# Staging of the DRAM-held operands (`ab`, `s4`) for the final down-projection: fetch and hi/lo split interleaved with the first pass of products

A Trainium2 kernel in Tile, reviewed for correctness before it was run.

## The reference

~~~python
import jax, jax.numpy as jnp
from jax import lax
import numpy as np
D_MODEL = 1024
BATCH = 1
SEQ = 512
DEPTH = 2
RW_HEADS = 8
RW_HEAD_DIM = 64
RW_WIDTH = RW_HEADS * RW_HEAD_DIM
RW_DECAY_RANK = 64
RW_ICLR_RANK = 64
RW_GATE_RANK = 128
RW_COLS = 3 * RW_WIDTH + RW_DECAY_RANK + RW_ICLR_RANK + RW_GATE_RANK
RW_GN_EPS = 64e-5
RET_HEADS = 4
RET_QK_DIM = 64
RET_V_DIM = 128
RET_QK_WIDTH = RET_HEADS * RET_QK_DIM
RET_V_WIDTH = RET_HEADS * RET_V_DIM
RET_COLS = 2 * RET_QK_WIDTH + 2 * RET_V_WIDTH
RET_CHUNK = 128
ROPE_BASE = 10000.0
SG_GROUPS = 4
SG_CHUNK = 128
SG_WIDTH = 512
SG_GROUP_DIM = SG_WIDTH // SG_GROUPS
SG_COLS = 2 * SG_WIDTH
N_BRANCH = 3
BRANCH_WIDTH = 512
GATE_COLS = N_BRANCH * D_MODEL
IN_COLS = RW_COLS + RET_COLS + SG_COLS + GATE_COLS
D_FF = 2816
CONV_WIDTH = 3
EPS = 1e-6
kernel_name = "hybrid_rwkv7_retention_sgu_gated_merge"
def rmsnorm(x, g):
    xf = x.astype(jnp.float32)
    y = xf * lax.rsqrt(jnp.mean(xf * xf, axis=-1, keepdims=True) + EPS) * g.astype(jnp.float32)
    return y.astype(x.dtype)
def rwkv7_scan(r, w, k, v, kk, a):
    B, S, H, N = r.shape
    def step(state, inp):
        r_t, w_t, k_t, v_t, kk_t, a_t = inp
        sa = jnp.einsum('bhvk,bhk->bhv', state, -kk_t)
        state = (state * w_t[:, :, None, :]
                 + sa[..., None] * (kk_t * a_t)[:, :, None, :]
                 + v_t[..., None] * k_t[:, :, None, :])
        y = jnp.einsum('bhvk,bhk->bhv', state, r_t)
        return state, y
    xs = tuple(jnp.moveaxis(t.astype(jnp.float32), 1, 0) for t in (r, w, k, v, kk, a))
    s0 = jnp.zeros((B, H, N, N), jnp.float32)
    _, ys = lax.scan(step, s0, xs)
    return jnp.moveaxis(ys, 0, 1)
def rwkv7_branch(p, mu, w0, w_up, a0, a_up, g_up, k_k, k_a, r_k, lnx_g, lnx_b):
    B, S, _ = p.shape
    p_prev = jnp.pad(p, ((0, 0), (1, 0), (0, 0)))[:, :S]
    p = p + mu * (p_prev - p)
    cuts = [RW_WIDTH, 2 * RW_WIDTH, 3 * RW_WIDTH, 3 * RW_WIDTH + RW_DECAY_RANK,
            3 * RW_WIDTH + RW_DECAY_RANK + RW_ICLR_RANK]
    r, k, v, wd, ad, gd = jnp.split(p, cuts, axis=-1)
    w = -jax.nn.softplus(-(w0 + jnp.tanh(wd) @ w_up)) - 0.5
    decay = jnp.exp(-jnp.exp(w.astype(jnp.float32)))
    a = jax.nn.sigmoid(a0 + ad @ a_up)
    g = jax.nn.sigmoid(gd) @ g_up
    kk = (k * k_k).astype(jnp.float32)
    k = k * (1.0 + (a - 1.0) * k_a)
    def heads(t):
        return t.reshape(B, S, RW_HEADS, RW_HEAD_DIM)
    r, k, v, decay, a, kk = map(heads, (r, k, v, decay, a, kk))
    kk = kk / jnp.maximum(jnp.sqrt(jnp.sum(kk * kk, axis=-1, keepdims=True)), 1e-12)
    y = rwkv7_scan(r, decay, k, v, kk, a)
    mean = jnp.mean(y, axis=-1, keepdims=True)
    var = jnp.mean(jnp.square(y - mean), axis=-1, keepdims=True)
    y = (y - mean) * lax.rsqrt(var + RW_GN_EPS) * lnx_g + lnx_b
    y = y + jnp.sum(r * k * r_k, axis=-1, keepdims=True) * v
    return (y.reshape(B, S, RW_WIDTH) * g).astype(p.dtype)
def rotary(t, cos, sin):
    t1, t2 = jnp.split(t, 2, axis=-1)
    c = cos[None, :, None, :]
    s = sin[None, :, None, :]
    return jnp.concatenate([t1 * c - t2 * s, t2 * c + t1 * s], axis=-1)
def retention_branch(p, cos, sin):
    B, S, _ = p.shape
    nC = S // RET_CHUNK
    q, k, v, g = jnp.split(p, [RET_QK_WIDTH, 2 * RET_QK_WIDTH, 2 * RET_QK_WIDTH + RET_V_WIDTH], axis=-1)
    q = rotary(q.reshape(B, S, RET_HEADS, RET_QK_DIM), cos, sin)
    k = rotary(k.reshape(B, S, RET_HEADS, RET_QK_DIM), cos, sin) * (RET_QK_DIM ** -0.5)
    v = v.reshape(B, S, RET_HEADS, RET_V_DIM)
    def chunks(t):
        return t.reshape(B, nC, RET_CHUNK, RET_HEADS, t.shape[-1]).transpose(0, 3, 1, 2, 4)
    qc, kc, vc = chunks(q), chunks(k), chunks(v)
    log_gamma = jnp.log(1.0 - 2.0 ** (-5.0 - jnp.arange(RET_HEADS, dtype=jnp.float32)))
    pos = jnp.arange(RET_CHUNK, dtype=jnp.float32)
    diff = pos[:, None] - pos[None, :]
    decay_in = jnp.where(diff[None] >= 0,
                         jnp.exp(jnp.maximum(diff, 0.0)[None] * log_gamma[:, None, None]), 0.0)
    scores = jnp.einsum('bhnid,bhnjd->bhnij', qc, kc) * decay_in[:, None]
    inner = jnp.einsum('bhnij,bhnje->bhnie', scores, vc)
    k_dec = jnp.exp((RET_CHUNK - 1.0 - pos)[None] * log_gamma[:, None])
    kv = jnp.einsum('bhnjd,bhnje,hj->nbhde', kc, vc, k_dec).astype(jnp.float32)
    chunk_decay = jnp.exp(RET_CHUNK * log_gamma)[None, :, None, None]
    def step(R, kv_n):
        return R * chunk_decay + kv_n, R
    _, R_prev = lax.scan(step, jnp.zeros((B, RET_HEADS, RET_QK_DIM, RET_V_DIM), jnp.float32), kv)
    q_dec = jnp.exp((pos + 1.0)[None] * log_gamma[:, None])
    cross = jnp.einsum('bhnid,nbhde,hi->bhnie', qc, R_prev, q_dec)
    y = (inner + cross).transpose(0, 2, 3, 1, 4).reshape(B, S, RET_HEADS, RET_V_DIM)
    y = y * lax.rsqrt(jnp.mean(y * y, axis=-1, keepdims=True) + EPS)
    return (y.reshape(B, S, RET_V_WIDTH) * jax.nn.silu(g)).astype(p.dtype)
def sgu_branch(p, ln_g, ln_b, w_s, b_s):
    B, S, _ = p.shape
    nC = S // SG_CHUNK
    z = jax.nn.gelu(p, approximate=False)
    u, v = jnp.split(z, 2, axis=-1)
    vf = v.astype(jnp.float32)
    mean = jnp.mean(vf, axis=-1, keepdims=True)
    var = jnp.mean(jnp.square(vf - mean), axis=-1, keepdims=True)
    v = ((vf - mean) * lax.rsqrt(var + EPS) * ln_g + ln_b).astype(p.dtype)
    vc = v.reshape(B, nC, SG_CHUNK, SG_GROUPS, SG_GROUP_DIM)
    causal = jnp.tril(jnp.ones((SG_CHUNK, SG_CHUNK), dtype=bool))
    w = jnp.where(causal[None], w_s, 0.0)
    mixed = jnp.einsum('gij,bnjgd->bnigd', w, vc) + b_s.T[:, :, None]
    return u * mixed.reshape(B, S, SG_WIDTH)
def conv_ffn(h, w_up, conv_w, conv_b, w_down):
    S = h.shape[1]
    u = h @ w_up
    up = jnp.pad(u, ((0, 0), (CONV_WIDTH - 1, 0), (0, 0)))
    c = conv_b
    for j in range(CONV_WIDTH):
        c = c + conv_w[j] * up[:, j:j + S]
    gate, val = jnp.split(c, 2, axis=-1)
    return (jax.nn.silu(gate) * val) @ w_down
def _normal(k, shape, scale):
    return scale * jax.random.normal(k, shape, jnp.float32)
def setup_inputs(seed: int = 0) -> dict:
    key = jax.random.key(seed)
    ks = jax.random.split(key, 32)
    L = DEPTH
    f32 = jnp.float32
    return {
        "x": jax.random.normal(ks[0], (BATCH, SEQ, D_MODEL), f32),
        "norm1_g": 1.0 + _normal(ks[1], (L, D_MODEL), 0.05),
        "w_in": _normal(ks[2], (L, D_MODEL, IN_COLS), D_MODEL ** -0.5),
        "rw_mu": jax.random.uniform(ks[3], (L, RW_COLS), f32),
        "rw_w0": jax.random.uniform(ks[4], (L, RW_WIDTH), f32, -6.0, 1.0),
        "rw_w_up": _normal(ks[5], (L, RW_DECAY_RANK, RW_WIDTH), 0.1 * RW_DECAY_RANK ** -0.5),
        "rw_a0": _normal(ks[6], (L, RW_WIDTH), 0.1),
        "rw_a_up": _normal(ks[7], (L, RW_ICLR_RANK, RW_WIDTH), 0.3 * RW_ICLR_RANK ** -0.5),
        "rw_g_up": _normal(ks[8], (L, RW_GATE_RANK, RW_WIDTH), RW_GATE_RANK ** -0.5),
        "rw_k_k": 0.85 + _normal(ks[9], (L, RW_WIDTH), 0.05),
        "rw_k_a": 1.0 + _normal(ks[10], (L, RW_WIDTH), 0.05),
        "rw_r_k": _normal(ks[11], (L, RW_HEADS, RW_HEAD_DIM), 0.1),
        "rw_lnx_g": 1.0 + _normal(ks[12], (L, RW_HEADS, RW_HEAD_DIM), 0.05),
        "rw_lnx_b": _normal(ks[13], (L, RW_HEADS, RW_HEAD_DIM), 0.02),
        "sg_ln_g": 1.0 + _normal(ks[14], (L, SG_WIDTH), 0.05),
        "sg_ln_b": _normal(ks[15], (L, SG_WIDTH), 0.02),
        "sg_w_s": _normal(ks[16], (L, SG_GROUPS, SG_CHUNK, SG_CHUNK), SG_CHUNK ** -0.5),
        "sg_b": 1.0 + _normal(ks[17], (L, SG_GROUPS, SG_CHUNK), 0.1),
        "w_branch": _normal(ks[18], (L, N_BRANCH, BRANCH_WIDTH, D_MODEL), BRANCH_WIDTH ** -0.5),
        "w_out": _normal(ks[19], (L, D_MODEL, D_MODEL), 0.5 * D_MODEL ** -0.5),
        "norm2_g": 1.0 + _normal(ks[20], (L, D_MODEL), 0.05),
        "ffn_w_up": _normal(ks[21], (L, D_MODEL, 2 * D_FF), D_MODEL ** -0.5),
        "ffn_conv_w": _normal(ks[22], (L, CONV_WIDTH, 2 * D_FF), CONV_WIDTH ** -0.5),
        "ffn_conv_b": _normal(ks[23], (L, 2 * D_FF), 0.02),
        "ffn_w_down": _normal(ks[24], (L, D_FF, D_MODEL), 0.5 * D_FF ** -0.5),
        "final_g": 1.0 + _normal(ks[25], (D_MODEL,), 0.05),
    }
def reference(x, norm1_g, w_in, rw_mu, rw_w0, rw_w_up, rw_a0, rw_a_up, rw_g_up, rw_k_k, rw_k_a,
              rw_r_k, rw_lnx_g, rw_lnx_b, sg_ln_g, sg_ln_b, sg_w_s, sg_b, w_branch, w_out,
              norm2_g, ffn_w_up, ffn_conv_w, ffn_conv_b, ffn_w_down, final_g):
    B, S, _ = x.shape
    inv_freq = 1.0 / (ROPE_BASE ** jnp.linspace(0.0, 1.0, RET_QK_DIM // 2, dtype=jnp.float32))
    ang = jnp.arange(S, dtype=jnp.float32)[:, None] * inv_freq[None, :]
    cos, sin = jnp.cos(ang), jnp.sin(ang)
    in_cuts = [RW_COLS, RW_COLS + RET_COLS, RW_COLS + RET_COLS + SG_COLS]
    for l in range(DEPTH):
        h = rmsnorm(x, norm1_g[l])
        p = h @ w_in[l]
        p_rw, p_ret, p_sg, gate_logits = jnp.split(p, in_cuts, axis=-1)
        y_rw = rwkv7_branch(p_rw, rw_mu[l], rw_w0[l], rw_w_up[l], rw_a0[l], rw_a_up[l], rw_g_up[l],
                            rw_k_k[l], rw_k_a[l], rw_r_k[l], rw_lnx_g[l], rw_lnx_b[l])
        y_ret = retention_branch(p_ret, cos, sin)
        y_sg = sgu_branch(p_sg, sg_ln_g[l], sg_ln_b[l], sg_w_s[l], sg_b[l])
        branches = jnp.stack([y_rw, y_ret, y_sg], axis=2)
        proj = jnp.einsum('bsgc,gcd->bsgd', branches, w_branch[l])
        gates = jax.nn.sigmoid(gate_logits.reshape(B, S, N_BRANCH, D_MODEL))
        x = x + jnp.sum(gates * proj, axis=2) @ w_out[l]
        x = x + conv_ffn(rmsnorm(x, norm2_g[l]), ffn_w_up[l], ffn_conv_w[l], ffn_conv_b[l], ffn_w_down[l])
    return rmsnorm(x, final_g)
_drawn_inputs = setup_inputs
def setup_inputs(seed=0):
    import zlib
    import numpy as np
    out = dict(_drawn_inputs(seed))
    spreads = {}
    factors = {'rw_w_up': 8.0,
     'rw_a0': 6.153,
     'rw_k_k': 6.454,
     'rw_k_a': 5.313,
     'rw_lnx_g': 5.555,
     'rw_lnx_b': 8.0,
     'sg_ln_g': 6.454,
     'sg_ln_b': 24.82,
     'ffn_conv_b': 4.939,
     'sg_b': 3.161,
     'norm2_g': 2.828}
    for name, (base, spread) in spreads.items():
        noise = np.random.default_rng([zlib.crc32(name.encode()), seed]).standard_normal(out[name].shape)
        drawn = base * np.exp(spread * noise) if base else spread * noise
        out[name] = __import__('jax').numpy.asarray(drawn.astype(out[name].dtype))
    for name, factor in factors.items():
        out[name] = (out[name] * factor).astype(out[name].dtype)
    return out
~~~

## The kernel before

This version passed the check below.

Parts that the change does not touch are left out, as marked.

~~~python
import math
from contextlib import ExitStack, nullcontext, suppress
import numpy as np
import concourse.bass as bass
from concourse import mybir
F32 = mybir.dt.float32
F32R = mybir.dt.float32r
AF = mybir.ActivationFunctionType
ALU = mybir.AluOpType
AX = mybir.AxisListType
ADD, SUB, MUL, POW, MAX = ALU.add, ALU.subtract, ALU.mult, ALU.pow, ALU.max
L = 2
D = 1024
S = 512
NC = 4
NFF = 22
DFF = 2816
RWC, RETC, SGC = 1792, 1536, 1024
NU, NR, NFP = 31, 16, 39
FILL = (36, 2, 1)
KEPT = 6
PRE = {(0, "f", 2): 0, (0, "f", 4): 1, (0, "f", 6): 2, (0, "f", 8): 3, (0, "d", 0): 4, (0, "d", 1): 5, (0, "d", 2): 6, (0, "d", 3): 7,
       (0, "d", 4): 8, (0, "d", 5): 9, (0, "d", 6): 10}
SEQ = "0 H 0 S 0 U S U S 0 S 0 0 S 2 2 Y 0 0 2 1 2 1 2 1 2 1 2 1 2 1 1 1"
NRAW = 3
AHEAD = {None: 2, "p": 4, "r": 3, "f": 3, "u": 5, "q": 4}
DEEP = 6
EXP_HALF = math.exp(-0.5)
PC = {}
# ... lines 30 to 34 left out
NPC = _o
CC = {}
# ... lines 37 to 40 left out
NCC = _o
class Emit:
    def __init__(self, ctx, tc, a, plan=None):
# ... lines 44 to 47 left out
        tp = lambda n, b, **k: ctx.enter_context(tc.tile_pool(name=n, bufs=b, **k))
# ... lines 49 to 60 left out
    def u(self, shape=(128, 512), dt=F32, n="u"):
        return self.up.tile(list(shape), dt, name=self.nm(n), tag="u")
    def acc(self, shape=(128, 512)):
        return self.pa.tile(list(shape), F32, name=self.nm("acc"), tag="acc")
    def sm(self, shape=(128, 512)):
        return self.ps.tile(list(shape), F32, name=self.nm("sm"), tag="sm")
    def small(self, shape, n="s", bufs=None):
        kw = {} if bufs is None else {"bufs": bufs}
        return self.sp.tile(list(shape), F32, name=self.nm(n), tag=n, **kw)
    def rw(self, shape, n, bufs):
        return self.rwp.tile(list(shape), F32, name=self.nm(n), tag=n, bufs=bufs)
    def r(self, shape=(128, 512), dt=F32, n="r"):
        return self.rg.tile(list(shape), dt, name=self.nm(n), tag="r")
# ... lines 74 to 96 left out
    def load(self, u):
        name, l, i, c0, n, _ = u
        raw = self.u(n="wr") if u[5] == "q" and self.nraw % 2 else self.wp.tile([128, 512], F32, name=self.nm("wr"), tag="wr", bufs=NRAW)
# ... lines 100 to 104 left out
    def part(self, u):
        raw, n, pool = self.raws.pop(0), u[4], u[5]
        self.turn = (self.turn + 1) % 5 if pool in ("p", "q") else 4
        if pool is None or self.turn < 3:
            hi, lo = [self.wp.tile([128, 512], F32R, name=self.nm(t), tag=t, bufs=3) for t in ("wh", "wl")]
# ... lines 110 to 115 left out
        self.npart += 1
    def split(self, src, al=None):
        al = al or self.u
        hi, lo = al(dt=F32R, n="hi"), al(dt=F32R, n="lo")
        self.nc.scalar.copy(hi, src)
        self.nc.vector.tensor_tensor(lo, src, hi, op=SUB)
        return hi, lo
    def mm3(self, ps, w, x, start, stop, **kw):
        (wh, wl), (xh, xl) = w, x
# ... lines 125 to 134 left out
    def matFg(self, ps, w, xs):
        K = len(xs)
        for k0 in range(0, K, 4):
            nk = min(4, K - k0)
            hi, lo = self.unit(*w[:3], w[3] + k0 * 128, nk * 128)
            for j in range(nk):
                k = k0 + j
                sl = slice(j * 128, j * 128 + 128)
                self.mm3(ps, (hi[:, sl], lo[:, sl]), xs[k], k == 0, k == K - 1)
            yield
    def colF(self, l, idx):
# ... lines 146 to 168 left out
    def norm_z(self, st, xj, gname):
        g = self.p(gname, len(st["z"]))
        hi, lo = self.u(dt=F32R, n="hi"), self.u(dt=F32R, n="lo")
        self.kept(self.nc.scalar.activation(hi, xj, AF.Copy, scale=g))
        self.kept(self.nc.vector.scalar_tensor_tensor(lo, xj, g, hi, op0=MUL, op1=SUB))
        st["z"].append((hi, lo))
    def norm_sq(self, st, xj):
        sq = self.u(n="sq")
# ... lines 177 to 185 left out
    def trip(self, t, q):
        d = self.dp.tile([128, 512], F32, name=self.nm("tr"))
        q.dma_start(d, t)
        return d
    def presum(self, l, stage, m):
        if self.pre:
            q, b = self.pre.pop()
            V = self.nc.vector
            V.tensor_tensor(b[3], b[3], b[1], op=SUB)
            V.tensor_tensor(b[1], b[1], b[0], op=SUB)
            V.tensor_tensor(b[0], b[0], b[3], op=ADD)
            V.tensor_tensor(b[2], b[2], b[0], op=SUB)
            for p, t in zip((7, 5, 6, 4), (b[3], b[1], b[0], b[2])):
                self.tsum[q, p] = self.dp.tile([128, 512], F32, name=self.nm("ts"))
                self.nc.gpsimd.dma_start(self.tsum[q, p], t)
        q = PRE.get((l, stage, m))
        if q is not None:
            b = self.fpre.pop(0) if stage == "f" else [self.u(n="pre") for _ in range(4)]
            for i, t in enumerate(b):
                self.nc.gpsimd.dma_start(t, self.a["wdt"][0, 2 * q + i // 2][:, i % 2 * 512:i % 2 * 512 + 512])
            self.pre.append((q, b))
    def norm_new(self):
        return {"z": [], "acc": None}
    def norm_stats(self, st):
# ... lines 210 to 215 left out
        self.rsT = self.small((128, 4), "rs")
        nc.gpsimd.tensor_tensor(self.rsT, ms, self.c("mhalf")[:, 0:4], op=POW)
    def norm_rows(self):
        pb = self.sm()
        for c in range(NC):
            self.tc.keep_in_program_order(self.nc.tensor.transpose(pb[:, c * 128:c * 128 + 128], self.rsT[:, c:c + 1].to_broadcast([128, 128]), self.c("ident")))
        self.rsF = self.small((128, 512), "rsF", bufs=1)
        self.nc.scalar.copy(self.rsF, pb)
    def norm_bcast(self, st, cols):
        nc, po = self.nc, self.tc.keep_in_program_order
        hi, lo = st["sq"]
        pb = self.sm()
        po(nc.tensor.matmul(pb, self.ones, lo, start=True, stop=False))
        po(nc.tensor.matmul(pb, self.ones, hi, start=False, stop=True))
        rms = self.u(n="rms")
        nc.scalar.activation(rms, pb, AF.Sqrt, scale=1.0 / D, bias=self.c("eps"))
# ... lines 232 to 235 left out
        if cols:
# ... lines 237 to 239 left out
            for b in range(4):
                nc.gpsimd.tensor_copy(self.rsT[32 * b:32 * b + 32, :], t[32 * b:32 * b + 32, :, b, 0])
    def firstF(self, l, ids, st, at):
        self.h = st["z"]
# ... lines 244 to 246 left out
        for i, g in enumerate(gs + gs):
            if i == at[0]:
                if len(at) > 1:
                    self.norm_stats(st)
                else:
                    self.norm_bcast(st, l and ids[0] == 12)
            if i == at[-1] and len(at) > 1:
                self.norm_rows()
            next(g)
        self.pin = False
        return pss
    def c(self, n):
        i = list(CC).index(n)
        end = list(CC.values())[i + 1] if i + 1 < len(CC) else NCC
        return self.con[:, CC[n]:end]
    def p(self, n, j):
        return self.pc[:, PC[n] + j:PC[n] + j + 1]
    def run(self):
        nc, tc, a, V = self.nc, self.tc, self.a, self.nc.vector
        self.con = self.cp.tile([128, NCC], F32, name="con")
        self.pre, self.tsum = [], {}
        self.rst = self.cp.tile([128, 512], F32, name="rst")
        self.bonesR = self.cp.tile([128, 128], F32R, name="bonesR")
        self.ones = self.cp.tile([128, 128], F32R, name="ones")
# ... lines 271 to 274 left out
        self.pc = self.sp.tile([128, 64], F32, name="g1", tag="g1", bufs=1)
        st = self.norm_new()
        xs = [self.u(n="x") for _ in range(8)]
        self.keep = True
        with tc.high_priority():
            tc.keep_in_program_order(nc.scalar.dma_start(self.pc[:, 0:8], a["pcols"][0][:, PC["n1"]:PC["n1"] + 8]))
            for j in range(8):
                tc.keep_in_program_order((nc.scalar if j in (1, 3) else nc.sync).dma_start(xs[j], a["xT"][:, j, :]))
                if self.plan and j in (0, 2, 3):
                    self.load(self.plan[self.nraw])
        tc.keep_in_program_order(nc.scalar.copy(self.small((128, 1), "ms"), self.rst[:, 0:1]))
        tc.keep_in_program_order(nc.scalar.copy(self.ones, self.rst[:, 0:128]))
        for step in "z0 w z1 z2 z3 w w z4 z5 w z6 z7 w s0 s1 s2 w s3 s4 s5 s6 s7".split():
            if step == "w":
                if self.plan:
                    if self.nraw == self.npart:
                        self.load(self.plan[self.nraw])
                    self.part(self.plan[self.npart])
            elif step[0] == "z":
                self.norm_z(st, xs[int(step[1])], "n1")
            else:
                self.norm_sq(st, xs[int(step[1])])
        self.keep = False
        self.load_pc(0)
        tc.keep_in_program_order(nc.scalar.dma_start(self.con, a["con"]))
        xd = [a["xT"][:, j, :] for j in range(8)]
        for l in range(L):
# ... lines 302 to 304 left out
            st["sq"] = self.split(st["acc"])
            act = self.ffn_up(l, st, x if l == L - 1 else None)
            if l == L - 1:
                self.last(act)
            else:
                st = self.norm_new()
                x, xd = self.ffn_down(l, act, x, st)
                st["sq"] = self.split(st["acc"])
            self.rp.__exit__(None, None, None)
            self.fp = None
    def load_pc(self, l):
        self.pc = self.sp.tile([128, NPC], F32, name=self.nm("pc"), tag="pc")
        self.tc.keep_in_program_order(self.nc.scalar.dma_start(self.pc, self.a["pcols"][l]))
    def mixer(self, l, nst):
        self.pool = None
        with self.tc.tile_pool(name=f"rw{l}", bufs=1) as rp:
            self.rwp = rp
# ... lines 322 to 325 left out
        self.rp = self.tc.tile_pool(name=f"ff{l}", bufs=NFP)
        self.fp = self.rp.__enter__()
        self.gup, self.bs, self.ws = self.f(n="gup"), self.f((128, 4, 128), n="bs"), self.f((128, 4, 128), n="ws")
        with self.tc.high_priority():
            self.nc.sync.dma_start(self.gup, self.a["gup"][l])
        self.nc.sync.dma_start(self.bs.rearrange("p g i -> p (g i)"), self.a["sgb"][l:l + 1, :].to_broadcast([128, 512]))
        self.nc.sync.dma_start(self.ws, self.a["sgw"][l])
        self.pool = "f"
        sg, out = self.sgu_v(l), self.rwkv_out(l, *st)
        self.nc.vector.tensor_tensor(self.ws, self.ws, self.c("le").unsqueeze(1).to_broadcast([128, 4, 128]), op=MUL)
        self.qk = []
        for c in range(NC):
            self.qk.append(self.f(n="qkT"))
            self.turned(self.qk[c], self.f(n="qkt"), self.ro[c], self.nc.sync)
        self.wsp = self.split(self.ws.rearrange("p g i -> p (g i)"), self.f)
        for step in (sg, sg, out, sg, None, out, sg, out, out):
            next(step) if step else self.sgu_bias()
        yrw, ysg, mg, out, m2 = self.yrw, [], [], [], 0
        self.pool = "r"
        rest = self.sgu_u(l, range(2, 4))
        rows = iter([(None, 0, (0, 1)), (0, 1), (1, 2, (2,)), (2, 3, (3,)), (3, None)])
        for step in SEQ.split():
            if step == "S":
                ysg += self.ret_row(*next(rows))
            elif step == "H":
                self.ret_heads()
            elif step == "U":
                next(rest), next(rest)
            elif step == "Y":
                yret = self.ret_out()
            elif step == "0":
                mg.append(self.merge(l, 0, len(mg), yrw))
            elif step == "2":
                mg[m2] = self.merge(l, 2, m2, ysg, mg[m2])
                m2 += 1
            else:
                out.append(self.split(self.merge(l, 1, len(out), yret, mg[len(out)], self.nc.vector), self.f))
        return out
    def fillers(self, l):
# ... lines 365 to 368 left out
    def gates(self, l):
        self.gd = {}
        for br in range(3):
            for m in range(8):
# ... lines 373 to 380 left out
                d = self.dp.tile([128, 512], F32, name=self.nm("gd"))
# ... lines 382 to 389 left out
    def f(self, shape=(128, 512), dt=F32, n="a"):
        return self.fp.tile(list(shape), dt, name=self.nm(n), tag="a")
    def rwkv(self, l, nst):
        nc, V, A, a = self.nc, self.nc.vector, self.nc.scalar, self.a
        T, P = nc.tensor, nc.gpsimd
# ... lines 395 to 409 left out
        for i in range(2):
            wua, s = self.u(n="wua"), self.u(dt=F32R, n="wus")
            self.tc.keep_in_program_order(nc.scalar.dma_start(wua, a["wua"][l, i]))
            A.copy(s, wua)
            Ws.append((wua, s))
        ids, at = ((12, 4, 0), (3,)) if l else ((12, 4, 0, 8), (6, 7))
        ready = dict(zip(ids, self.firstF(l, ids, nst, at)))
        for i, (wua, s) in enumerate(Ws):
            self.tc.keep_in_program_order(P.tensor_tensor(s[64:128, :], wua[64:128, :], s[64:128, :], op=SUB))
            Ws[i] = s
        def col(m):
            ps = ready.pop(m) if m in ready else self.colF(l, m)
            p = self.r(n="rwp")
            V.tensor_tensor(p, ps, self.rsF, op=MUL)
# ... lines 424 to 429 left out
        for i in range(2):
            x = self.u(n="wax")
            for h in range(2):
# ... lines 433 to 435 left out
                else:
                    P.tensor_copy(o, s)
            hi, lo = self.u(dt=F32R, n="hi"), self.u(dt=F32R, n="lo")
            A.copy(hi, x)
            P.tensor_tensor(lo, x, hi, op=SUB)
            Xs.append((hi, lo))
        GB = self.rwp.tile([128, 32, 128], F32, name=self.nm("GB"))
        F = self.rwp.tile([128, 4, 8], F32, name=self.nm("F"))
        xb, U, St = [self.rwp.tile([128, 4, 64], F32, name=self.nm(n)) for n in ("XB", "U", "S")]
# ... lines 445 to 451 left out
        def prep(m):
# ... lines 453 to 468 left out
            V.tensor_tensor_scan(ci, self.rst, ld, 0.0, op0=MUL, op1=ADD)
            V.tensor_tensor(cx[:, :, 1:65], q8(ci), q8(ci)[:, :, 31:32].to_broadcast([128, 8, 64]), op=SUB)
            V.tensor_scalar(cx[:, :, 0:1], q8(ci)[:, :, 31:32], -1.0, None, op0=MUL)
            Eout = ci
# ... lines 473 to 489 left out
            for g in range(2):
                pB, pK = [self.sm((128, 4, 128)) for _ in range(2)]
                for j in range(4):
                    c = 4 * g + j
                    for h in range(2):
                        i = T.matmul(pK[hv[1 - h], j, :], bk[hv[h], c, 1, :], x[hv[h], c, :], start=True, stop=True)
                        if c or h:
                            po(i)
                        po(T.matmul(pB[hv[h], j, :], bk[hv[h], c, 0, :], x[hv[h], c, :], start=True, stop=True))
                A.copy(GB[:, 8 * m + 4 * g:8 * m + 4 * g + 4, :], pB)
                A.copy(y[:, 4 * g:4 * g + 4, :], pK)
            for h in range(2):
                yr, gr = y[hv[h]].rearrange("p c (a t) -> p c a t", a=2), GB[hv[h], 8 * m:8 * m + 8, 64:128]
# ... lines 503 to 514 left out
        if l == 0:
            self.tc.keep_in_program_order(V.memset(self.rst[:, 0:512:64], 0.0))
            A.copy(self.bonesR, self.c("bones"))
        cols3(0)
        if l:
            self.pool = "p"
        cols3(1)
        self.pool = "p"
        prep(0)
        cols3(2)
# ... lines 525 to 535 left out
        def turn(o, d, head):
            n = o.shape[1] // 2
            for h in range(2):
                for j in range(2):
                    r = 64 * head(h) + 32 * j
                    nc.sync.dma_start(o[r:r + 32, :].rearrange("d (e x) -> d e x", e=2), d[hv[h], j * n:j * n + n].rearrange("(e d) x -> d e x", d=32))
        def vturn(m):
            t, o = self.r(n="vT"), self.r(n="Vt")
            V.transpose(t.rearrange("p (j c d) -> p c j d", j=2, d=32), Vf[m].rearrange("p (c j d) -> p c j d", j=2, d=32))
            turn(o, self.trip(t, nc.sync), lambda h: 1 - h)
            Vf[m] = o
        def bturn(m, g):
            t, o = self.r(n="bkT"), self.r(n="bkS")
            V.transpose(t.rearrange("p (q c d) -> p c q d", c=4, d=32), BK[m][:, 4 * g:4 * g + 4].rearrange("p c a (e d) -> p c (a e) d", d=32))
            d = self.trip(t, nc.sync)
            for a in range(2):
                turn(o[:, 256 * a:256 * a + 256], d[:, 256 * a:256 * a + 256], lambda h: h ^ a)
# ... lines 553 to 557 left out
        for b in range(4):
            q, R, O = b % 2, slice(32 * b, 32 * b + 32), slice(32 * (b ^ 1), 32 * (b ^ 1) + 32)
            A.copy(sw[R], pr[O, :, q::2])
            V.tensor_tensor(n2[R], pr[R, :, q::2], sw[R], op=ADD)
        n2 = n2.rearrange("p m c -> p (m c)")
        V.tensor_scalar(n2, n2, 1e-24, None, op0=MAX)
        V.reciprocal(n2, n2)
        self.pool = None
        def turns():
            for m in range(4):
# ... lines 568 to 572 left out
        while back:
            po(A.copy(*back.pop(0)))
        self.fill(1, True)
        self.fill(FILL[2], True)
        Q = self.sm((128, 2, 4, 64))
        for m, h in mh:
            mm(Q[hv[h], 1, m, :], Y[m][hv[1 - h], 0, 0:64], vop(hv[1 - h], m, 0), m == 0)
        for c in range(8):
# ... lines 581 to 584 left out
            for i in range(2):
                if back and c > 1:
                    po(A.copy(*back.pop(0)))
                if c < 2:
                    bturn(2 * c + i, 1)
# ... lines 590 to 595 left out
            Q = self.sm((128, 2, 4, 64)) if c < 7 else None
            for i in (0, 4, 5, 6, 7, 1, 2, 3):
                for h in range(2):
                    m, o = i % 4, 1 - h
                    if c < 7 and i < 4:
                        mm(Q[hv[h], 0, m, :], BK[m][hv[o], c, 1, :], vop(hv[o], m, c), m == 0)
                    elif c < 7:
                        mm(Q[hv[h], 1, m, :], Y[m][hv[o], c + 1, 0:64], vop(hv[o], m, c + 1))
                    if i < 4:
                        mm(P1[hv[h], 1, m, :], GB[hv[h], 8 * m + c, 0:64], xb[hv[h], m, :], c == m == 0)
                    else:
                        mm(P1[hv[o], 0, m, :], Y[m][hv[o], c, 64:128], vop(hv[o], m, c))
            A.copy(U, P1[:, 1])
            self.fill(FILL[2], True)
            for m, h in mh:
# ... lines 611 to 622 left out
            for h in range(2):
                A.copy(y[yr].rearrange("p (m h d) -> p m h d", h=2, d=64)[:, :, h, :], py[hv[1 - h]])
            if c % 2 == 0:
                continue
# ... lines 627 to 629 left out
            V.tensor_scalar(s1, s1, 1.0 / 64, None, op0=MUL)
            V.tensor_tensor(h8(y), h8(y), s1.unsqueeze(2).to_broadcast([128, 8, 64]), op=SUB)
            sq = self.r(n="ysq")
            A.activation(sq, y, AF.Square)
# ... lines 634 to 636 left out
            rs = self.small((128, 8), "rs8")
            nc.gpsimd.tensor_tensor(rs, s2, self.c("mhalf")[:, 0:8], op=POW)
            V.tensor_tensor(h8(y), h8(y), rs.unsqueeze(2).to_broadcast([128, 8, 64]), op=MUL)
            o = self.r(n="yF")
            self.turned(o, self.r(n="yt"), y, nc.sync)
            yT.append(o)
        return yT, bv, gd
# ... lines 644 to 659 left out
    def solve(self, G, n2, then):
        V, A, T = self.nc.vector, self.nc.scalar, self.nc.tensor
# ... lines 662 to 664 left out
        def diag(d):
            for i, R in enumerate(grp):
                g = G[R, :, 32 * (i % 2):32 * (i % 2) + 32]
                o, s = (d[R], g) if d is GD else (g, d[R])
                if i < 2:
                    A.copy(o, s)
                else:
                    self.nc.gpsimd.tensor_copy(o, s)
        GD = self.rw((128, 32, 32), "cs", 3)
        diag(GD)
        for h in range(2):
            self.nc.gpsimd.memset(G[64 * h + 32:64 * h + 64, :, 0:32], 0.0)
        NS = self.rw((128, 32, 32), "cs", 3)
        TS = self.rw((128, 32, 32), "cs", 3)
        TMP = self.rwp.tile([128, 288], F32, name=self.nm("TMP"))
# ... lines 680 to 692 left out
        TD = self.rw((128, 32, 32), "cs", 3)
        for e in (slice(0, 16), slice(16, 32)):
            V.transpose(TD[:, :, e].rearrange("p u s -> p s u"), TS[:, :, e].rearrange("p t s -> p s t"))
        TT = self.rw((128, 32, 32), "cs", 3)
# ... lines 697 to 699 left out
        then()
        lo = [slice(64 * h, 64 * h + 32) for h in range(2)]
        hi = [slice(64 * h + 32, 64 * h + 64) for h in range(2)]
        self.fill(FILL[0])
        zs = [self.r((128, 16, 32), n="zs") for _ in range(2)]
        z = [[self.sm((128, 16, 32)) for _ in range(2)] for _ in range(2)]
        for g, i in [(g, i) for g in range(2) for i in range(16)]:
            for h in range(2):
                po(T.matmul(z[g][h][(hi, lo)[i % 2][h], i, :], G[lo[h], 16 * g + i, 32:64], TD[lo[h], 16 * g + i, :], start=True, stop=True))
        for g in range(2):
            for h in range(2):
                for e in range(2):
                    (V.tensor_copy if h else A.copy)(zs[g][hi[h], e::2], z[g][h][(hi, lo)[e][h], e::2])
        self.fill(FILL[1], True)
        pt = [[self.sm((128, 16, 32)) for _ in range(2)] for _ in range(2)]
        for g, i in [(g, i) for g in range(2) for i in range(16)]:
            for h in range(2):
                po(T.matmul(pt[g][h][(lo, hi)[i % 2][h], i, :], zs[g][hi[h], i, :], TT[hi[h], 16 * g + i, :], start=True, stop=True))
        for g in range(2):
            for h in range(2):
                for e in range(2):
                    (V.tensor_copy if h else A.copy)(G[lo[h], 16 * g + e:16 * g + 16:2, 32:64], pt[g][h][(lo, hi)[e][h], e::2])
    def ret_proj(self, l):
        nc, V, A, a = self.nc, self.nc.vector, self.nc.scalar, self.a
# ... lines 724 to 759 left out
    def tabs(self, l, c):
        t = [self.u((128, 2, 256), n="tab") for _ in range(2)]
        for i in range(2):
            self.nc.gpsimd.dma_start(t[i], self.a["rot"][:, i, c:c + 2, :])
        return t
    def rotate(self, l, qs, tabs):
        nc, V, a, po = self.nc, self.nc.vector, self.a, self.tc.keep_in_program_order
        for c in range(NC):
            s = qs.pop(0)
            tab = tabs[c // 2]
            src = s.rearrange("p (h e d) -> p h e d", e=2, d=32)
            Cc, Ss = [t[:, c % 2, :].rearrange("p (h d) -> p h d", d=32) for t in tab]
            o = self.u(n="ro")
            ov = o.rearrange("p (h e d) -> p h e d", e=2, d=32)
            b = self.u((128, 8, 2, 32), n="rb_")
            po(V.tensor_tensor(ov, src, Cc.unsqueeze(2).to_broadcast([128, 8, 2, 32]), op=MUL))
            po(V.tensor_tensor(b[:, :, 0, :], src[:, :, 1, :], Ss, op=MUL))
            yield
            po(V.tensor_tensor(b[:, :, 1, :], src[:, :, 0, :], Ss, op=MUL))
            po(V.tensor_tensor(ov[:, :, 0, :], ov[:, :, 0, :], b[:, :, 0, :], op=SUB))
            po(V.tensor_tensor(ov[:, :, 1, :], ov[:, :, 1, :], b[:, :, 1, :], op=ADD))
            self.ro.append(o)
            yield
    def ret_heads(self):
        A, V = self.nc.scalar, self.nc.vector
        self.qF, self.kF = [], []
        for c in range(NC):
            t = self.r((128, 4, 4, 32), n="qF")
            A.copy(t, self.qk[c].rearrange("p (a j d) -> p j a d", j=4, d=32))
            t = t.rearrange("p j a d -> p j (a d)")
            self.qF.append(t[:, 0:2])
# ... lines 791 to 798 left out
    def ret_row(self, read, score, gates=()):
# ... lines 800 to 817 left out
        if read is not None:
            y = self.u((128, 2, 2, 128), n="ry")
            for h in range(2):
                A.copy(y[:, :, h, :], X[h][:, 0:2, :])
        if score is not None:
            sc = self.u((128, 2, 2, 128), n="sc")
# ... lines 824 to 827 left out
            if score < NC - 1:
                kd, v = self.kd.pop(0), self.vt[score]
                pk = self.sm((128, 2, 128))
                for j, h in hd:
# ... lines 832 to 840 left out
        if read is not None:
# ... lines 842 to 847 left out
            rr = self.small((128, 4), "rrr")
            nc.gpsimd.tensor_tensor(rr, ss, self.c("mhalf")[:, 0:4], op=POW)
            for i in range(4):
                o = g[:, 128 * i:128 * i + 128]
# ... lines 852 to 861 left out
    def sgu_v(self, l):
        nc, V, A, a = self.nc, self.nc.vector, self.nc.scalar, self.a
        self.vg = []
        for c, ps in self.supT(l, 30):
# ... lines 866 to 873 left out
            rs = self.small((128, 1), "brs")
            nc.gpsimd.tensor_tensor(rs, ve, self.c("mhalf")[:, 0:1], op=POW)
            V.tensor_scalar(v, v, mv[:, 0:1], rs[:, 0:1], op0=SUB, op1=MUL)
            self.vg.append(v)
            yield
# ... lines 879 to 898 left out
    def sgu_out(self, g):
        V, T = self.nc.vector, self.nc.tensor
# ... lines 901 to 908 left out
    def merge(self, l, br, m, y, sum=None, add=None):
        nc = self.nc
        t = self.f(n="gth")
        nc.gpsimd.dma_start(t, self.gd[br, m])
        ps = self.acc()
        self.matF(ps, ("wall", l, 58 + br * 4 + m // 2, m % 2 * 512), y)
        nc.vector.scalar_tensor_tensor(t, t, 1.0, ps, op0=ADD, op1=MUL)
        if sum is None:
            return t
        (add or nc.gpsimd).tensor_tensor(sum, sum, t, op=ADD)
        return sum
    def wout(self, l, mg, xd, st):
        nc, V = self.nc, self.nc.vector
        out = []
        for m in range(8):
            xi = self.u(n="xi")
            nc.sync.dma_start(xi, xd[m])
            ps = self.acc()
            self.matF(ps, ("wall", l, 70 + m, 0), mg)
# ... lines 928 to 932 left out
    def ffn_up(self, l, st, x):
# ... lines 934 to 936 left out
        def at(**kw):
            nt[0] += 1
            return (self.f if nt[0] <= NFP else self.r)(dt=F32R, n="ah")
        act = []
        first = self.firstF(l, (78, 79, 80), st, (3,))
        if l == 0:
            self.fpre = [[self.f(n="pre") for _ in range(4)] for _ in range(4)]
        for i in range(NFF):
            if l == 0 and i % 2 == 0 and 2 <= i <= 10:
                self.presum(l, "f", i)
            if x and i % 2 == 1 and i < 17:
                o = self.r(n="xt")
                self.turned(o, self.r(n="xT"), x[i // 2], nc.gpsimd)
                self.xt.append(o.rearrange("p (a c d) -> p c a d", c=4, d=32))
            cs = []
            for j in (i, NFF + i):
                ps = first.pop(0) if first else self.colF(l, 78 + 2 * i + (j >= NFF))
                u = self.u(n="fu")
                V.tensor_tensor(u, ps, self.rsF, op=MUL)
# ... lines 956 to 965 left out
            if l < L - 1:
                act.append(self.split(th, at))
            elif i % 2 == 0:
                even = th
            else:
                act.append(self.halves(even, th, i // 2, at))
        return act
    def halves(self, a, b, q, at):
        V, P, h = self.nc.vector, self.nc.gpsimd, [slice(0, 256), slice(256, 512)]
        s, d = [self.wp.tile([128, 512], F32, name=self.nm(t), tag=t, bufs=3) for t in ("wh", "wl")]
        ab = self.dp.tile([128, 512], F32, name=self.nm("ab"))
        if q % 2 == 0:
            self.s4 = self.dp.tile([128, 512], F32, name=self.nm("s4"))
        P.dma_start(ab[:, h[0]], a[:, h[0]])
        P.dma_start(ab[:, h[1]], b[:, h[0]])
        V.tensor_tensor(s[:, h[0]], a[:, h[1]], b[:, h[1]], op=ADD)
        V.tensor_tensor(s[:, h[1]], s[:, h[0]], a[:, h[0]], op=SUB)
        V.tensor_tensor(d[:, h[0]], b[:, h[0]], s[:, h[1]], op=SUB)
        P.dma_start(self.s4[:, h[q % 2]], d[:, h[0]])
        V.tensor_tensor(b[:, h[0]], a[:, h[0]], a[:, h[1]], op=SUB)
        return self.split(s, at), self.split(b, at), ab, self.s4
    def ffn_down(self, l, act, x, st):
        nc, V = self.nc, self.nc.vector
        self.load_pc(l + 1)
        xd = []
        for m in range(8):
            ps = self.acc()
            self.matF(ps, ("wdn", l, m, 0), act)
            V.scalar_tensor_tensor(x[m], ps, 0.5, x[m], op0=MUL, op1=ADD)
            self.norm_z(st, x[m], "n1")
            self.norm_sq(st, x[m])
            d = self.dp.tile([128, 512], F32, name=self.nm("xd"))
            nc.gpsimd.dma_start(d, x[m])
            xd.append(d)
            self.presum(l, "d", m)
        return x, xd
    def last(self, act):
        nc, V, A, P, po = self.nc, self.nc.vector, self.nc.scalar, self.nc.gpsimd, self.tc.keep_in_program_order
        Q, H = NFF // 2, [slice(0, 512), slice(512, 1024)]
        fg = [self.u(n="fg") for _ in range(2)]
        ss, bias = self.small((128, NC), "fss", 1), self.small((128, NC), "fbi", 1)
        self.pin = True
        def unit(p, q):
            if p > 3:
                return self.unit("tsum", 0, (q, p), 0)
            return self.unit("wdt", 0, 2 * q + (p > 1), 512 * (p == 3))
        def prod(ps, x, at, r, w, first, end, **kw):
            cs = slice(at + 128 * r, at + 128 * r + 128)
            self.mm3(ps, (x[0][:, cs], x[1][:, cs]), w, first, end, **kw)
        def spill(src, n):
            o = self.u(n="sp")
            nc.gpsimd.dma_start(o[:, :n], src[:, :n])
            hi, lo = self.f(dt=F32R, n="hi"), self.f(dt=F32R, n="lo")
            A.copy(hi[:, :n], o[:, :n])
            V.tensor_tensor(lo[:, :n], o[:, :n], hi[:, :n], op=SUB)
            return hi, lo
        def half(ps):
            t = self.f(n="v")
            po(A.activation(t, ps, AF.Copy, scale=0.5))
            return t
        def addx(ps, h, c):
            y = self.f(n="v")
            for j in range(4):
                v = lambda t: t[:, 128 * j:128 * j + 128].rearrange("p (a d) -> p a d", d=32)
                x = self.xt[4 * h + j][:, c]
                V.scalar_tensor_tensor(v(y), v(ps), 0.5, x, op0=MUL, op1=ADD)
            return y
        def plus(y, ps, z):
            return V.scalar_tensor_tensor(y, ps, 0.5, z, op0=MUL, op1=ADD)
        def square(y, s):
            return A.activation(self.u(n="sq")[:, 0:y.shape[1]], y, AF.Square, accum_out=s)
        def factor(s, b):
            rs = self.small((128, 1), "frs", 4)
            po(A.activation(rs, s, AF.Sqrt, scale=1.0 / D, bias=b))
            po(V.reciprocal(rs, rs))
            return rs
        pss = {p: [(self.acc if p in (7, 5) else self.sm)() for _ in range(2)] for p in (7, 5, 6, 4)}
        self.pool, ab, s4, e1, f0 = "q", [], [], [], []
        for q in range(Q):
            s, t = act[q][:2]
            for p in (7, 5, 6, 4) if q < Q - 1 else (6, 7, 5, 4):
                w = unit(p, q)
                x, at = {7: (t, 0), 5: (s, 0), 6: (s, 256), 4: (t, 256)}[p]
                for r in range(2):
                    prod(pss[p][r], x, at, r, w, q == 0, q == Q - 1)
                if q == Q - 1 and p in (6, 7):
                    for r in range(2):
                        (e1 if p == 6 else f0).append(half(pss[p][r]))
            if q == 1:
                for h in range(2):
                    nc.gpsimd.dma_start(fg[h], self.a["fgr"][:, H[h]].to_broadcast([128, 512]))
            if q:
                ab.append(spill(act[q - 1][2], 512))
        out = {1: pss[6], 2: [self.acc() for _ in range(2)], 3: [self.acc() for _ in range(2)]}
        def go(p, q, r, w):
            x, at = {1: lambda: (ab[q], 0), 2: lambda: (ab[q], 256), 3: lambda: (s4[q // 2], q % 2 * 256)}[p]()
            prod(out[p][r], x, at, r, w, q == 0 and p > 1, q == Q - 1, skip_group_check=p == 1)
        v = {}
        for q in range(Q):
            if q == 1:
                ab.append(spill(act[Q - 1][2], 512))
            w = unit(1, q)
            for r in range(2):
                go(1, q, r, w)
            if q % 2 or q == Q - 1:
                s4.append(spill(act[q][3], 512 if q % 2 else 256))
            if q < 2:
                v[2, q], v[3, q] = addx(pss[5][q], 1, 2 + q), addx(pss[5][q], 1, q)
            elif q < 4:
                v[1, q - 2] = addx(pss[4][q - 2], 0, q)
            elif q < 6:
                y, r = e1[q - 4], q - 4
                for j in range(4):
                    c = lambda t: t[:, 128 * j:128 * j + 128].rearrange("p (a d) -> p a d", d=32)
                    V.tensor_tensor(c(y), self.xt[j][:, r], c(y), op=SUB)
                v[0, r] = y
        for q in range(Q):
            w = unit(2, q)
            for r in range(2):
                go(2, q, r, w)
            if q < 2:
                plus(f0[q], out[1][q], f0[q])
                plus(v[0, q], out[1][q], v[0, q])
                plus(v[3, q], out[1][q], v[3, q])
            elif q in (2, 5):
                r = q // 5
                c, ya, yb = 2 + r, v[1, r], v[2, r]
                V.tensor_tensor(ya, ya, f0[r], op=ADD)
                V.tensor_tensor(yb, yb, f0[r], op=ADD)
                s1, b = self.small((128, 1), "fs1"), bias[:, c:c + 1]
                square(ya, ss[:, c:c + 1])
                square(yb, s1)
                V.tensor_scalar(b, ss[:, c:c + 1], 1.0 / D, 1e-6, op0=MUL, op1=ADD)
                rs = self.small((128, 1), "frs", 4)
                A.activation(rs, s1, AF.Sqrt, scale=1.0 / D, bias=b)
                V.reciprocal(rs, rs)
                V.scalar_tensor_tensor(ya, ya, rs, fg[0], op0=MUL, op1=MUL)
                nc.gpsimd.dma_start(self.a["out"][c, :, 0:512], ya)
                V.scalar_tensor_tensor(yb, yb, rs, fg[1], op0=MUL, op1=MUL)
                nc.gpsimd.dma_start(self.a["out"][c, :, 512:1024], yb)
        for q in range(Q - KEPT):
            w = unit(3, q)
            for r in range(2):
                go(3, q, r, w)
            if q in (1, 3):
                r, y = q // 2, v[0, q // 2]
                plus(y, out[2][r], y)
                square(y, ss[:, r:r + 1])
                V.tensor_scalar(bias[:, r:r + 1], ss[:, r:r + 1], 1.0 / D, 1e-6, op0=MUL, op1=ADD)
                V.tensor_tensor(y, y, fg[0], op=MUL)
        self.pool = "u"
        ws = [unit(3, q) for q in range(Q - KEPT, Q)]
        for r in range(2):
# ... lines 1119 to 1122 left out
            if r == 0:
# ... lines 1124 to 1128 left out
                po(V.scalar_tensor_tensor(y, y, rs, fg[1], op0=MUL, op1=MUL))
                nc.sync.dma_start(self.a["out"][r, :, 512:1024], y)
                continue
            s = [self.small((128, 1), f"fs{i}", 1) for i in (2, 3)]
# ... lines 1133 to 1136 left out
            for i in range(2):
                h = slice(256 * i, 256 * i + 256)
                po(V.scalar_tensor_tensor(y[:, h], y[:, h], rs, fg[1][:, h], op0=MUL, op1=MUL))
                nc.sync.dma_start(self.a["out"][r, :, 512 + 256 * i:768 + 256 * i], y[:, h])
                po(A.activation(ya[:, h], ya[:, h], AF.Copy, scale=rs))
                nc.scalar.dma_start(self.a["out"][r, :, 256 * i:256 * i + 256], ya[:, h])
_INV_FREQ = [float.fromhex(s) for s in (
# ... lines 1144 to 1176 left out
def _chunks(w):
    K, N = w.shape
# ... lines 1179 to 1217 left out
def kernel(**inputs):
# ... lines 1219 to 1223 left out
    for last in (False, True):
        nc = _bacc.Bacc("TRN2", target_bir_lowering=False, num_devices=1)
        args = {n: nc.dram_tensor(n, v.shape, F32, kind="ExternalInput").ap() for n, v in arrays.items()}
        args["out"] = nc.dram_tensor("out", (NC, 128, D), F32, kind="ExternalOutput").ap()
# ... lines 1228 to 1237 left out
~~~

## The change

The last layer's down projection spills two operand families, `ab` and `s4`, to DRAM and needs them back as float32r hi/lo pairs. The change splits `spill` into `fetch`, an early load on the sync queue, and `both`, the later split on ScalarE and VectorE. A schedule `side(i)` places these between the 44 weight units of the first pass. The loads then land well before their splits, the splits keep a fixed place among the weight splits, and little staging work remains in the second pass.

~~~diff
--- before.py
+++ after.py
@@ -1011,15 +1011,28 @@
             return self.unit("wdt", 0, 2 * q + (p > 1), 512 * (p == 3))
         def prod(ps, x, at, r, w, first, end, **kw):
             cs = slice(at + 128 * r, at + 128 * r + 128)
             self.mm3(ps, (x[0][:, cs], x[1][:, cs]), w, first, end, **kw)
-        def spill(src, n):
+        def fetch(src, n):
             o = self.u(n="sp")
-            nc.gpsimd.dma_start(o[:, :n], src[:, :n])
+            po(nc.sync.dma_start(o[:, :n], src[:, :n]))
+            return o, n
+        def both(o, n):
             hi, lo = self.f(dt=F32R, n="hi"), self.f(dt=F32R, n="lo")
-            A.copy(hi[:, :n], o[:, :n])
-            V.tensor_tensor(lo[:, :n], o[:, :n], hi[:, :n], op=SUB)
+            po(A.copy(hi[:, :n], o[:, :n]))
+            po(V.tensor_tensor(lo[:, :n], o[:, :n], hi[:, :n], op=SUB))
             return hi, lo
+        def side(i):
+            if i % 4 == 1 and i // 4 < Q:
+                raws.append(fetch(act[i // 4][2], 512))
+            if i % 8 == 3 and i // 8 < 5:
+                raws.append(fetch(act[i // 4 + 1][3], 512))
+            if i == 42:
+                raws.append(fetch(act[Q - 1][3], 256))
+            if i >= 8 and i % 4 == 0:
+                ab.append(both(*raws.pop(0)))
+            if i >= 10 and i % 8 == 2 and len(s4) < 5:
+                s4.append(both(*raws.pop(0)))
         def half(ps):
             t = self.f(n="v")
             po(A.activation(t, ps, AF.Copy, scale=0.5))
             return t
@@ -1039,13 +1052,16 @@
             po(A.activation(rs, s, AF.Sqrt, scale=1.0 / D, bias=b))
             po(V.reciprocal(rs, rs))
             return rs
         pss = {p: [(self.acc if p in (7, 5) else self.sm)() for _ in range(2)] for p in (7, 5, 6, 4)}
-        self.pool, ab, s4, e1, f0 = "q", [], [], [], []
+        self.pool, ab, s4, e1, f0, raws, n = "q", [], [], [], [], [], 0
+        self.keep = True
         for q in range(Q):
             s, t = act[q][:2]
             for p in (7, 5, 6, 4) if q < Q - 1 else (6, 7, 5, 4):
                 w = unit(p, q)
+                side(n)
+                n += 1
                 x, at = {7: (t, 0), 5: (s, 0), 6: (s, 256), 4: (t, 256)}[p]
                 for r in range(2):
                     prod(pss[p][r], x, at, r, w, q == 0, q == Q - 1)
                 if q == Q - 1 and p in (6, 7):
@@ -1053,23 +1069,23 @@
                         (e1 if p == 6 else f0).append(half(pss[p][r]))
             if q == 1:
                 for h in range(2):
                     nc.gpsimd.dma_start(fg[h], self.a["fgr"][:, H[h]].to_broadcast([128, 512]))
-            if q:
-                ab.append(spill(act[q - 1][2], 512))
         out = {1: pss[6], 2: [self.acc() for _ in range(2)], 3: [self.acc() for _ in range(2)]}
         def go(p, q, r, w):
             x, at = {1: lambda: (ab[q], 0), 2: lambda: (ab[q], 256), 3: lambda: (s4[q // 2], q % 2 * 256)}[p]()
             prod(out[p][r], x, at, r, w, q == 0 and p > 1, q == Q - 1, skip_group_check=p == 1)
         v = {}
         for q in range(Q):
-            if q == 1:
-                ab.append(spill(act[Q - 1][2], 512))
             w = unit(1, q)
+            if q == 0:
+                ab.append(both(*raws.pop(0)))
+            elif q == 2:
+                ab.append(both(*raws.pop(0)))
+            elif q == 4:
+                s4.append(both(*raws.pop(0)))
             for r in range(2):
                 go(1, q, r, w)
-            if q % 2 or q == Q - 1:
-                s4.append(spill(act[q][3], 512 if q % 2 else 256))
             if q < 2:
                 v[2, q], v[3, q] = addx(pss[5][q], 1, 2 + q), addx(pss[5][q], 1, q)
             elif q < 4:
                 v[1, q - 2] = addx(pss[4][q - 2], 0, q)
~~~

## The check

The check is the build for the chip, then a run in the instruction-level simulator with its race detector on. The run must end, and the outputs must be finite and agree with the reference within bounds. The ways it can end:

A. it passes
B. a data race: two accesses to the same memory (SBUF, PSUM or DRAM) that nothing orders, a PSUM bank conflict among them
C. a semaphore race: a wait that different increments can meet, or an increment or clear that is not ordered with a wait and can change what the wait sees
D. deadlock or hang: instructions wait on each other for ever, whether the build finds the cycle, the simulator stops, or the run times out
E. NaN or inf turns up in an output or on the way
F. wrong values: finite, but they differ from the reference by more than the check allows
G. a read of memory that was never written or still holds another tile's data, or an access out of bounds
H. the build refuses the kernel: no space, an operand or instruction that the hardware rules do not allow, or a check of the builder such as low-precision accumulation
I. the chip stops the program with an error

## The review, before the run

**FIFO order.** `side` runs for n = 0..43.
- `ab` fetches come at 1, 5, …, 41. `s4` fetches come at 3, 11, 19, 27, 35, and the 256-wide tail at 42.
- Pops into `ab` come at 8, 12, …, 40 (nine). Pops into `s4` come at 10, 18, 26, 34, 42 (five).
- Walking the list, each pop meets the right kind: ab0, s4_0, ab1, ab2, s4_1, …, ab8, s4_4. That leaves ab9, ab10, s4_5 for q = 0, 2, 4 of the next loop. Safe.

**Indices and widths.** `act[i // 4 + 1][3]` gives act[1], 3, 5, 7, 9, each with both halves written. The tail uses n = 256 and is read only at columns 0..255. Safe.

**DRAM ordering.** The spill writes are traced in `halves` during `ffn_up`. The reads go through the same DRAM tiles, so Tile orders them even though the queue is now sync. Safe.

**Staging `u` slots.** `raws` holds at most four. The pool elsewhere holds eight `x` tiles and a growing set of hi/lo pairs. Its size is not shown, but this looks safe.

**PSUM and numerics.** Banks, start/stop flags and the arithmetic are unchanged.

**Slots of the `f` pool (tag "a", `bufs=NFP` = 39).** This place deserves the least trust. The 44 `ah` tiles take 39 `f` slots; the last five go to `r`.

In the first pass each finished q from 0 to 8 frees four slots, and q = 9 frees three. At i = 8 eight are free and two are taken; at i = 10 four of eight; at i = 40 all 39 are free and 26 are taken by splits. The first pass therefore fits.

Live `f` tiles entering the second loop:
- ab0..ab8: 18
- s4_0..s4_4: 10
- `e1` and `f0` from `half`: 4
- total: 32

Then, in code order of first writes:
- q = 0: ab9 hi and lo, 34; `v[2,0]` and `v[3,0]`, 36.
- q = 1: `v[2,1]` and `v[3,1]`, 38.
- q = 2: ab10 hi, 39; ab10 lo would be the 40th.
- Still to come: `v[1,0]`, `v[1,1]`, s4_5 hi and lo, 44 in all.

Nothing is released by then. Every `ab` pair is read again by `go(2, q, …)` at offset 256. The `s4` pairs are read only by `go(3, …)`. `e1` becomes `v[0, r]` in place, and `f0` and the `v` tiles are read in later passes. The earliest release is ab[0], after `go(2, 0, …)`.

But `go(1, 10, …)` needs ab10 lo and precedes `go(2, 0, …)` in the code. To break the circle, the scheduler would have to run the next pass's product first.

Two things stand against that. `po(V.tensor_tensor(lo[:, :n], …))` pins the waiting subtraction in VectorE's order. `self.keep = True` evidently pins the weight splits of `part` too, since the opening sequence interleaves `w` steps with kept `norm_z` work. Weight splits traced after ab10 then queue behind a subtraction that cannot start. At q = 4, `po(A.copy(hi…))` for s4_5 would block ScalarE the same way. From there unit (2, 0) is seven units ahead, while the look-ahead constants shown are 4 and 6.

**Why the old code survived the same 44 tiles.** It took `s4` late, at odd q of the second loop. ab10 was placed at q = 1 with 28 tiles live, and the 40th tile was s4_3 lo at q = 7. No product before the third pass needs that pair, its copy was not pinned, and `go(2, 0)` could release ab[0]. Moving five `s4` pairs into the first pass puts ten long-lived tiles ahead of ab10.

The bodies of `mm3` and `part` are not shown, so some doubt remains on whether PE could be reordered around the wait.

A 8%, B 1%, C 1%, D 85%, E 0.5%, F 1%, G 1%, H 2%, I 0.5%.

Forecast: D

## The result

The version deadlocked.

~~~text
DeadlockException: Deadlock detected!
Tile lo_3648_16820 (needed by I-16822, InstTensorTensor from kernel.py::1022) is waiting for a slot of tag 'a' of pool 'ff1' (bufs=39); all of that tag's slots are held by hi_3477_16243, hi_3486_16273, hi_3495_16303, hi_3510_16357, hi_3519_16387, hi_3528_16417, hi_3543_16471, hi_3552_16501, hi_3561_16531, hi_3576_16585, hi_3585_16615, hi_3594_16645, hi_3609_16699, hi_3623_16739, hi_3635_16771, hi_3647_16819, lo_3478_16244, lo_3487_16274, lo_3496_16304, lo_3511_16358, lo_3520_16388, lo_3529_16418, lo_3544_16472, lo_3553_16502, lo_3562_16532, lo_3577_16586, lo_3586_16616, lo_3595_16646, lo_3610_ [cut]
Tile wr_3659_16871 (needed by I-16872, InstDMACopy from kernel.py::102) is waiting for a slot of tag 'wr' of pool 'wp' (bufs=3); all of that tag's slots are held by wr_3625_16749, wr_3639_16791, wr_3650_16834.
If the tiles on a line above must be live at the same time, raise bufs= for their tag or give some of them another tag.
  line 1244, in kernel: with suppress(_Noted), _tile.TileContext(nc, schedule_with_timeline_sim=True) as tc, ExitStack() as ctx:
~~~

## The repair

A later version passed the same check. Against the failing version:

~~~diff
--- before.py
+++ after.py
@@ -1027,23 +1027,23 @@
             if i % 8 == 3 and i // 8 < 5:
                 raws.append(fetch(act[i // 4 + 1][3], 512))
             if i == 42:
                 raws.append(fetch(act[Q - 1][3], 256))
             if i >= 8 and i % 4 == 0:
                 ab.append(both(*raws.pop(0)))
             if i >= 10 and i % 8 == 2 and len(s4) < 5:
                 s4.append(both(*raws.pop(0)))
         def half(ps):
-            t = self.f(n="v")
+            t = self.u(n="e")
             po(A.activation(t, ps, AF.Copy, scale=0.5))
             return t
         def addx(ps, h, c):
-            y = self.f(n="v")
+            y = self.r(n="v")
             for j in range(4):
                 v = lambda t: t[:, 128 * j:128 * j + 128].rearrange("p (a d) -> p a d", d=32)
                 x = self.xt[4 * h + j][:, c]
                 V.scalar_tensor_tensor(v(y), v(ps), 0.5, x, op0=MUL, op1=ADD)
             return y
         def plus(y, ps, z):
             return V.scalar_tensor_tensor(y, ps, 0.5, z, op0=MUL, op1=ADD)
         def square(y, s):
             return A.activation(self.u(n="sq")[:, 0:y.shape[1]], y, AF.Square, accum_out=s)
~~~

## Which parts matter

Each of these was run through the same check:

- only the part of the repair at lines 1036 to 1036 (from `t = self.f(n="v")`) of the failing version: passed the check
- only the part of the repair at lines 1040 to 1040 (from `y = self.f(n="v")`) of the failing version: passed the check

## Why

The fault is too many long-lived tiles ahead of the `lo` of ab[10] under tag `a` of pool `ff1`, which has `bufs=NFP`, 39 slots.

The change keeps the same staged pairs but takes five `s4` pairs in the first pass, through `s4.append(both(*raws.pop(0)))` in `side`. The old code took them at odd q of the second loop, and it took ab[10] at q = 1, ahead of that step's two `addx` tiles; now ab[10] comes at q = 2, behind them. By the same count both versions hold 44 tiles in the end; what changed is which of them come before ab[10].

**Slots in code order**
- First pass: nine `ab` pairs (18) and five `s4` pairs (10).
- End of the first pass: four `half` tiles, `e1` and `f0`. Total 32.
- Second loop, q = 0: the tenth `ab` pair and two `addx` tiles. Total 36.
- q = 1: two `addx` tiles. Total 38.
- q = 2: `hi` of the eleventh `ab` pair. Total 39. Its `lo` is the 40th.

The message agrees. The waiter comes from line 1022, `po(V.tensor_tensor(lo[:, :n], o[:, :n], hi[:, :n], op=SUB))`. Sixteen `hi` tiles are listed, the last being `hi_3647_16819`, the partner of the waiting `lo_3648_16820`. The pairs before it number 14 + 1, so this is the sixteenth pair: ab[10], at q = 2.

**The circle**
- Every holder is first written before the waiter and has its last use in a later pass.
- The first release in code order is ab[0], after `go(2, 0, r, w)` in the third loop.
- `go(1, 10, r, w)` reads ab[10] and stands before that in the code. So the waiter needs a slot freed only by work placed behind its own reader.

The second line shows the weight stream stopped as well. `wr_3659_16871` comes later than the waiting `lo`, and the three raw tiles in its way still await their last readers. No `wh` or `wl` tile is reported short of a slot. That fits weight splits held back by order, but the body of `part` is left out.

**The repair**
- `y = self.r(n="v")` moves six `addx` tiles out of the pool. Demand falls from 44 to 38, which fits. Alone it passed.
- `t = self.u(n="e")` moves the four `half` tiles. Demand falls to 40, still one over. Alone it passed too. By this count the tile short of a slot is then the `lo` of the last `s4` pair, taken at q = 4 and read only in the last pass. `go(2, 0, …)` does not need it, so a release can come first. By the same way of counting, the old version also ran short, from the `lo` of its `s4` pair of q = 7 on, and it passed.

Either part is enough, and both together bring demand to 34. This is a cure: the tiles get room elsewhere, and no check is turned off.

The early `fetch` on `nc.sync`, the `raws` order and the `po` calls are unchanged by the repair. They need not go, although the early `s4` splits put ten long-lived tiles ahead of ab[10].

**Not settled**
- What kept `go(2, 0, …)` from running ahead of `go(1, 10, …)`: tensor-engine order in `mm3`, the pinned splits, or both.
- If the count of 40 is right, the `half`-only run shows that a pinned subtraction waiting for a slot is not fatal by itself.
- Whether dropping `po` or `self.keep` would also pass is not run.

## On a chip

The build stops with the exception, so no program reaches the chip. The same order of waits, were it emitted, could not be met there either: the Trainium skill's page "Debugging Trainium Hangs" names an unsatisfiable set of dependencies as a cause of hangs, but no chip run is shown.

## The review in hindsight

The review chose D and named the exact tile. The deciding step was the running total of tag `a` in order of first writes: "ab10 hi, 39; ab10 lo would be the 40th". The sixteenth `hi` in the message is that partner. It also placed the first release after `go(2, 0, …)` and the reader `go(1, 10, …)` before it.

One supporting step is weaker than it sounds: "Weight splits traced after ab10 then queue behind a subtraction that cannot start." It rests on what `part` does under `self.keep`, inferred from the opening sequence. In the run with only the `half` line repaired, the same count still leaves a pinned subtraction short of a slot, and that run passed. What the waiting tile feeds matters too: ab[10] is read before the first release, while the last `s4` pair is read long after it.

## What to carry to other kernels

When a change prefetches or splits operands earlier, recount the tag's live tiles at each first write in code order, including the small temporaries that share the tag. A pool that is over by this count may still work if the tile that waits is needed only after the first release. When the reader of the waiting tile stands before that release in the code, it can deadlock, unless the releasing work is able to run first. Here moving either group of temporaries to another pool passed; the pool that receives them has to be recounted too.
